# A change to a kernel

A Trainium2 kernel in Tile. Each change is traced through the code before it is run; then its result is given, and at the end why.

## The reference

~~~python
import math
import jax, jax.numpy as jnp
from jax import lax
import numpy as np
D_MODEL = 2048
BATCH = 1
SEQ = 2048
DEPTH = 1
D_MIX = D_MODEL
C_CONV = D_MIX // 2
HEAD_DIM = 64
N_HEADS = (D_MIX - C_CONV) // HEAD_DIM
N_KV = 2
GROUP = N_HEADS // N_KV
ATTN_W = N_HEADS * HEAD_DIM
KV_W = N_KV * HEAD_DIM
CONV_WIDTH = 31
WINDOW = 128
BLOCK = 128
LN_EPS = 1e-5
NEG_INF = -1e30
DEEPNORM_ALPHA = (2 * DEPTH) ** 0.25
DEEPNORM_BETA = (8 * DEPTH) ** -0.25
SPLIT_SIZES = (C_CONV, C_CONV, C_CONV, ATTN_W, KV_W, KV_W, ATTN_W)
D_IN = sum(SPLIT_SIZES)
SPLIT_POINTS = tuple(int(p) for p in np.cumsum(SPLIT_SIZES)[:-1])
kernel_name = "hybrid_conformer_conv_swa_sink_deepnorm"
def layer_norm(x, g, b):
    xf = x.astype(jnp.float32)
    mu = jnp.mean(xf, axis=-1, keepdims=True)
    var = jnp.mean(jnp.square(xf - mu), axis=-1, keepdims=True)
    y = (xf - mu) * lax.rsqrt(var + LN_EPS)
    return (y * g.astype(jnp.float32) + b.astype(jnp.float32)).astype(x.dtype)
def conformer_conv_branch(u_val, u_glu, conv_w, conv_b, ln_g, ln_b):
    h = u_val * jax.nn.sigmoid(u_glu)
    h = lax.conv_general_dilated(
        h, conv_w[:, None, :].astype(h.dtype), window_strides=(1,),
        padding=[(CONV_WIDTH - 1, 0)],
        dimension_numbers=("NWC", "WIO", "NWC"),
        feature_group_count=C_CONV) + conv_b
    h = layer_norm(h, ln_g, ln_b)
    return jax.nn.silu(h)
def swa_sink_attention(q, k, v, sinks):
    B, S, _ = q.shape
    nb = S // BLOCK
    q = q.reshape(B, nb, BLOCK, N_KV, GROUP, HEAD_DIM)
    k = k.reshape(B, nb, BLOCK, N_KV, HEAD_DIM)
    v = v.reshape(B, nb, BLOCK, N_KV, HEAD_DIM)
    pad = ((0, 0), (1, 0), (0, 0), (0, 0), (0, 0))
    kk = jnp.concatenate([jnp.pad(k, pad)[:, :-1], k], axis=2)
    vv = jnp.concatenate([jnp.pad(v, pad)[:, :-1], v], axis=2)
    scale = HEAD_DIM ** -0.5
    scores = jnp.einsum("bnqkgd,bnskd->bnkgqs", q, kk).astype(jnp.float32) * scale
    qi = jnp.arange(BLOCK)[:, None]
    si = jnp.arange(2 * BLOCK)[None, :]
    diff = qi + BLOCK - si
    band = (diff >= 0) & (diff < WINDOW)
    blk = jnp.arange(nb)[:, None, None]
    valid = band[None] & ((blk > 0) | (si >= BLOCK)[None])
    scores = jnp.where(valid[None, :, None, None], scores, NEG_INF)
    sink = sinks.astype(jnp.float32).reshape(1, 1, N_KV, GROUP, 1, 1)
    m = jnp.maximum(jnp.max(scores, axis=-1, keepdims=True), sink)
    p = jnp.exp(scores - m)
    denom = jnp.sum(p, axis=-1, keepdims=True) + jnp.exp(sink - m)
    probs = (p / denom).astype(vv.dtype)
    out = jnp.einsum("bnkgqs,bnskd->bnqkgd", probs, vv)
    return out.reshape(B, S, ATTN_W)
def hybrid_layer(x, w_in, b_in, conv_w, conv_b, conv_ln_g, conv_ln_b, sinks,
                 w_out, b_out, ln_g, ln_b):
    proj = jnp.einsum("bsd,de->bse", x, w_in) + b_in
    c_val, c_glu, c_gate, q, k, v, a_gate = jnp.split(proj, SPLIT_POINTS, axis=-1)
    y_conv = conformer_conv_branch(c_val, c_glu, conv_w, conv_b, conv_ln_g, conv_ln_b)
    y_conv = y_conv * jax.nn.silu(c_gate)
    y_attn = swa_sink_attention(q, k, v, sinks) * jax.nn.silu(a_gate)
    y = jnp.concatenate([y_conv, y_attn], axis=-1)
    y = jnp.einsum("bse,ed->bsd", y, w_out) + b_out
    return layer_norm(DEEPNORM_ALPHA * x + y, ln_g, ln_b)
def setup_inputs(seed: int = 0) -> dict:
    key = jax.random.key(seed)
    ks = jax.random.split(key, 12)
    f32 = jnp.float32
    x = jax.random.normal(ks[0], (BATCH, SEQ, D_MODEL), f32)
    w_in = jax.random.normal(ks[1], (DEPTH, D_MODEL, D_IN), f32) * D_MODEL ** -0.5
    b_in = jax.random.normal(ks[2], (DEPTH, D_IN), f32) * 0.02
    conv_w = jax.random.normal(ks[3], (DEPTH, CONV_WIDTH, C_CONV), f32) * CONV_WIDTH ** -0.5
    conv_b = jax.random.normal(ks[4], (DEPTH, C_CONV), f32) * 0.02
    conv_ln_g = 1.0 + 0.1 * jax.random.normal(ks[5], (DEPTH, C_CONV), f32)
    conv_ln_b = 0.02 * jax.random.normal(ks[6], (DEPTH, C_CONV), f32)
    sinks = 0.5 * jax.random.normal(ks[7], (DEPTH, N_HEADS), f32)
    w_out = (jax.random.normal(ks[8], (DEPTH, D_MIX, D_MODEL), f32)
             * D_MIX ** -0.5 * DEEPNORM_BETA)
    b_out = jax.random.normal(ks[9], (DEPTH, D_MODEL), f32) * 0.02
    ln_g = 1.0 + 0.1 * jax.random.normal(ks[10], (DEPTH, D_MODEL), f32)
    ln_b = 0.02 * jax.random.normal(ks[11], (DEPTH, D_MODEL), f32)
    return {"x": x, "w_in": w_in, "b_in": b_in, "conv_w": conv_w, "conv_b": conv_b,
            "conv_ln_g": conv_ln_g, "conv_ln_b": conv_ln_b, "sinks": sinks,
            "w_out": w_out, "b_out": b_out, "ln_g": ln_g, "ln_b": ln_b}
def reference(x, w_in, b_in, conv_w, conv_b, conv_ln_g, conv_ln_b, sinks,
              w_out, b_out, ln_g, ln_b):
    h = x
    for l in range(DEPTH):
        h = hybrid_layer(h, w_in[l], b_in[l], conv_w[l], conv_b[l], conv_ln_g[l],
                         conv_ln_b[l], sinks[l], w_out[l], b_out[l], ln_g[l], ln_b[l])
    return h
_drawn_inputs = setup_inputs
def setup_inputs(seed=0):
    import zlib
    import numpy as np
    out = dict(_drawn_inputs(seed))
    spreads = {}
    factors = {'b_in': 8.0,
     'conv_b': 8.0,
     'conv_ln_g': 3.658,
     'conv_ln_b': 8.0,
     'sinks': 8.0,
     'b_out': 3.325,
     'ln_b': 2.926}
    for name, (base, spread) in spreads.items():
        noise = np.random.default_rng([zlib.crc32(name.encode()), seed]).standard_normal(out[name].shape)
        drawn = base * np.exp(spread * noise) if base else spread * noise
        out[name] = __import__('jax').numpy.asarray(drawn.astype(out[name].dtype))
    for name, factor in factors.items():
        out[name] = (out[name] * factor).astype(out[name].dtype)
    return out
~~~

## The kernel

This version passes the check below. Parts that the changes do not touch are left out, as marked.

~~~python
from collections import deque
import concourse.bass as bass
import concourse.tile as tile
from concourse import mybir
from concourse.masks import make_identity, make_lower_triangular, make_upper_triangular
from concourse._compat import with_exitstack
F32 = mybir.dt.float32
F32R = mybir.dt.float32r
I32 = mybir.dt.int32
U32 = mybir.dt.uint32
AF = mybir.ActivationFunctionType
ALU = mybir.AluOpType
AX = mybir.AxisListType
P = 128
S = 2048
D = 2048
CC = 1024
NH = 16
HD = 64
TAPS = 31
EPS = 1e-5
ALPHA = 2.0 ** 0.25
NEG = -1e30
SC = 512
NCH = S // SC
# ... lines 26 to 41 stand in the diff
    nc = tc.nc
    V, A, G, T = nc.vector, nc.scalar, nc.gpsimd, nc.tensor
    ORDER = col_tiles()
    const = ctx.enter_context(tc.tile_pool(name="const", bufs=1))
    slots = ctx.enter_context(tc.tile_pool(name="slots", bufs=NSLOT))
    wraw = ctx.enter_context(tc.tile_pool(name="wraw", bufs=3))
    wspl = ctx.enter_context(tc.tile_pool(name="wspl", bufs=3))
    hpool = ctx.enter_context(tc.tile_pool(name="hpool", bufs=3))
    small = ctx.enter_context(tc.tile_pool(name="small", bufs=4))
    dram = ctx.enter_context(tc.tile_pool(name="dram", bufs=1, space=bass.MemoryType.DRAM))
# ... lines 52 to 54 left out
    ps_pt = ctx.enter_context(tc.tile_pool(name="ps_pt", bufs=1, space=bass.MemoryType.PSUM))
    ps_pv = ctx.enter_context(tc.tile_pool(name="ps_pv", bufs=1, space=bass.MemoryType.PSUM))
    queue = []
    def dma(out, in_):
        if queue:
            with tc.issue_after(queue.pop()):
                queue.append(nc.sync.dma_start(out=out, in_=in_).ins)
        else:
            queue.append(nc.sync.dma_start(out=out, in_=in_).ins)
    def slot(name, dt=F32):
        return slots.tile([P, 512], dt, tag="slot", name=name)
    def acc_bank(name):
        return ps_acc.tile([P, 512], F32, tag="acc", name=name)
    def cv_bank(name):
        return ps_cv.tile([P, 512], F32, tag="cv", name=name)
    def left_banks(name):
        return [f(f"{name}_{i}") for i, f in enumerate((acc_bank, acc_bank, cv_bank, cv_bank))]
    def score_banks(name):
        sc = ps_sc.tile([P, 2, 512], F32, tag="sc", name=f"{name}_s")
        return [sc[:, 0, :], sc[:, 1, :]]
    def right_banks(name):
        return score_banks(name) + [ps_pt.tile([P, 512], F32, tag="pt", name=f"{name}_t"),
                                    ps_pv.tile([P, 512], F32, tag="pv", name=f"{name}_v")]
    cst = const.tile([P, NCONST], F32, name="cst")
# ... lines 79 to 81 left out
    make_upper_triangular(nc, m_le, val=1.0, diag=True)
    m_gt = const.tile([P, P], F32, name="m_gt")
    make_lower_triangular(nc, m_gt, val=1.0, diag=False)
    m_jgt = const.tile([P, P], F32, name="m_jgt")
    make_upper_triangular(nc, m_jgt, val=1.0, diag=False)
    ones = const.tile([P, P], F32R, name="ones")
# ... lines 88 to 95 stand in the diff
        G.memset(t[:, 4 * P:5 * P].bitcast(F32), 0.0)
    for t in kl:
        G.memset(t.bitcast(F32), 0.0)
    vt = const.tile([P, 5, 2, P], F32R, name="vt")
    G.memset(vt.bitcast(F32), 0.0)
    def bc(t):
# ... lines 102 to 104 left out
    def copy(dst, src):
        A.activation(out=dst, in_=src, func=AF.Copy)
    def lo_part(eng, dst, src, hi):
        eng.tensor_tensor(out=dst, in0=src, in1=hi.bitcast(F32), op=ALU.subtract)
    def rsqrt_steps(v, y, tmp):
        st = [
            lambda: V.tensor_scalar(out=tmp.bitcast(I32), in0=v.bitcast(I32), scalar1=1, scalar2=None,
                                    op0=ALU.logical_shift_right),
            lambda: V.tensor_scalar(out=y.bitcast(I32), in0=tmp.bitcast(I32), scalar1=-1, scalar2=1597463007,
                                    op0=ALU.mult, op1=ALU.add),
        ]
        for _ in range(3):
            st += [
                lambda: V.tensor_tensor(out=tmp, in0=v, in1=y, op=ALU.mult),
                lambda: V.tensor_tensor(out=tmp, in0=tmp, in1=y, op=ALU.mult),
                lambda: V.tensor_scalar(out=tmp, in0=tmp, scalar1=-0.5, scalar2=1.5, op0=ALU.mult, op1=ALU.add),
                lambda: V.tensor_tensor(out=y, in0=y, in1=tmp, op=ALU.mult),
            ]
        return st
    def half_silu_parts(src, scale, bias, name):
        u, t = slot(name + "u"), slot(name + "t")
        A.activation(out=u, in_=src, func=AF.Identity, scale=scale, bias=bias)
        A.activation(out=t, in_=src, func=AF.Tanh, scale=scale, bias=bias)
        return u, t
    def silu_mul(dst, u, t):
        V.scalar_tensor_tensor(out=dst, in0=t, scalar=1.0, in1=u, op0=ALU.add, op1=ALU.mult)
    xraw = {}
    xs = {}
# ... lines 133 to 146 stand in the diff
        dma(out=cst, in_=consts)
        V.tensor_scalar(out=half[:, 0:42], in0=cst[:, O_BIN:O_BIN + 42], scalar1=0.5, scalar2=None, op0=ALU.mult)
        V.tensor_scalar(out=half[:, 42:58], in0=cst[:, O_CG:O_CG + 16], scalar1=0.5, scalar2=None, op0=ALU.mult)
        V.tensor_scalar(out=nsink, in0=cst[:, O_SK:O_SK + 16], scalar1=-1.0, scalar2=None, op0=ALU.mult)
    def load_x(c, k):
        t = xraw[c, k] = slot(f"xr{c}_{k}")
        dma(out=t, in_=xT[c, k])
    def split_x(c, k):
        t = xraw.pop((c, k))
        hi, lo = slot(f"xh{c}_{k}", F32R), slot(f"xl{c}_{k}", F32R)
# ... lines 157 to 193 stand in the diff
        lo_part(V, lo, src, hi)
    def mean_bcast(key, name):
        hi, lo = st.pop(key)
        ps = cv_bank(name)
        T.matmul(ps, ones, hi, start=True, stop=False)
# ... lines 199 to 210 stand in the diff
                if j == 0:
                    st["vsum"] = q
                else:
                    s = slot(f"vsum{c}_{j}")
                    G.tensor_tensor(out=s, in0=st["vsum"], in1=q, op=ALU.add)
# ... lines 216 to 238 stand in the diff
            for i in range(2):
                qs = st["q", 2 * r + i][kv]
                o = sc[:, kv * 2 + i, :]
                T.matmul(o, qs[:, b * P:(b + 1) * P], ks[kv][:, b * P:b * P + 256], start=True, stop=False)
                T.matmul(o, qs[:, b * P:(b + 1) * P], kl[kv][:, b * P:b * P + 256], start=False, stop=True)
        pr = slot(f"pr{c}_{r}_{b}")
        p3 = pr.rearrange("p (u j) -> p u j", u=4)
# ... lines 246 to 250 left out
        sm = small.tile([P, 5, 4], F32, tag="sm", name=f"sm{c}_{r}_{b}")
        V.tensor_reduce(out=sm[:, 0, :], in_=p3, op=ALU.max, axis=AX.X)
        V.scalar_tensor_tensor(out=sm[:, 1, :], in0=sm[:, 0, :], scalar=-(HD ** -0.5), in1=nsink[:, 4 * r:4 * r + 4],
                               op0=ALU.mult, op1=ALU.min)
        V.tensor_tensor(out=sm[:, 2, :], in0=sm[:, 1, :], in1=cst[:, O_SK + 4 * r:O_SK + 4 * r + 4], op=ALU.add)
        for u in range(4):
            A.activation(out=p3[:, u, :], in_=p3[:, u, :], func=AF.Exp, scale=HD ** -0.5, bias=sm[:, 1, u:u + 1],
                         accum_out=sm[:, 3, u:u + 1])
# ... lines 259 to 265 stand in the diff
        pt = ps_pt.tile([P, 4, P], F32, tag="pt", name=f"pt{c}_{r}_{b}")
        for u in range(4):
            T.transpose(out=pt[:, u, :], in_=pr[:, u * P:(u + 1) * P], identity=ident)
        res = []
        for n, m in (("c", m_le), ("u", m_gt)):
            raw = slot(f"pm{n}{c}_{r}_{b}")
            hi, lo = slot(f"ph{n}{c}_{r}_{b}", F32R), slot(f"pl{n}{c}_{r}_{b}", F32R)
# ... lines 273 to 277 left out
    def att_values(c, r, b):
        res = st.pop(("pm", r, b))
        pv = ps_pv.tile([P, 2, 256], F32, tag="pv", name=f"pv{c}_{r}_{b}")
        for kv in range(2):
            mv = slice(kv * 256, kv * 256 + 256)
            mm = []
            for n, (hi, lo) in enumerate(res):
                v = vt[:, b + 1 - n]
                mm.append((pv[:, kv, :], v[:, kv, :], hi[:, mv]))
                mm.append((pv[0:HD, kv, :], v[:, kv, 0:HD], lo[:, mv]))
            mm = [mm[0], mm[1], mm[3], mm[2]]
# ... lines 289 to 307 stand in the diff
            u = st["u"] = slot(f"gu{c}_{j}")
            A.activation(out=u, in_=ps, func=AF.Identity, scale=0.5, bias=bh)
# ... lines 310 to 320 stand in the diff
            for kv in range(2):
                rows = slice(kv * HD, (kv + 1) * HD)
                for dst in (rows, slice((1 - kv) * HD, (2 - kv) * HD)):
                    A.activation(out=ks[kv][dst, P:5 * P], in_=ps[rows], func=AF.Identity, bias=b1[rows])
                V.scalar_tensor_tensor(out=kl[kv][rows, P:5 * P], in0=ps[rows], scalar=b1[rows],
                                       in1=ks[kv][rows, P:5 * P].bitcast(F32), op0=ALU.add, op1=ALU.subtract)
        elif kind == "q":
            st["q", j] = [slot(f"q{kv}_{c}_{j}", F32R) for kv in range(2)]
            for kv in range(2):
                qs = st["q", j][kv]
                rows, other = slice(kv * HD, (kv + 1) * HD), slice((1 - kv) * HD, (2 - kv) * HD)
                A.activation(out=qs[rows], in_=ps[rows], func=AF.Identity, bias=b1[rows])
                V.scalar_tensor_tensor(out=qs[other], in0=ps[rows], scalar=b1[rows], in1=qs[rows].bitcast(F32),
                                       op0=ALU.add, op1=ALU.subtract)
        elif kind == "v":
            raw = slot(f"vraw{c}")
            A.activation(out=raw, in_=ps, func=AF.Identity, bias=b1)
            copy(vt[:, 0], vt[:, 4].bitcast(F32))
            pt = ps_pt.tile([P, 4, P], F32, tag="pt", name=f"vT{c}")
            for b in range(NB):
                T.transpose(out=pt[:, b, :], in_=raw[:, b * P:(b + 1) * P], identity=ident)
            for kv in range(2):
                src = pt[:, :, kv * HD:(kv + 1) * HD]
# ... lines 344 to 353 stand in the diff
        return t
    def load_xn(c, s, d):
        t = st["zx", c, s, d] = slot(f"xn{c}_{s}_{d}")
        r = c * SC + s * P
        dma(out=t, in_=x[r:r + P, d * 512:(d + 1) * 512])
    def scale_xn(c, s, d, bo):
        t = st["zx", c, s, d]
        V.scalar_tensor_tensor(out=t, in0=t, scalar=ALPHA, in1=bo, op0=ALU.mult, op1=ALU.add)
# ... lines 362 to 365 left out
        V.bn_stats(out=st["bn", c, s][:, d, :], in_=z)
# ... lines 367 to 373 left out
    def add(a, b):
        V.tensor_tensor(out=a, in0=a, in1=b, op=ALU.add)
    def evac_out(blk, i, dp, tp):
        ps = st["banks", dp][tp]
# ... lines 378 to 393 left out
        elif i == 4:
            add(st["zx", *c21], ps)
            z_done(*c21)
        elif i == 5:
            add(st["zx", *c12], ps)
            add(st["zx", *c22], ps)
# ... lines 400 to 458 stand in the diff
        w = small.tile([P, 4, 4], F32, tag="w", name=f"w{c}_{ss[0]}")
        for k, s in enumerate(ss):
            V.bn_aggr(out=mv[:, k, :], in_=st["bn", c, s])
        V.tensor_scalar(out=w[:, 0, 0:n], in0=mv[:, 0:n, 1], scalar1=EPS, scalar2=None, op0=ALU.add)
        for f in rsqrt_steps(w[:, 0, 0:n], w[:, 1, 0:n], w[:, 2, 0:n]):
            f()
# ... lines 465 to 471 left out
        V.scalar_tensor_tensor(out=z, in0=z, scalar=mean, in1=st["g", d], op0=ALU.subtract, op1=ALU.mult)
        V.scalar_tensor_tensor(out=z, in0=z, scalar=rstd, in1=st["b", d], op0=ALU.mult, op1=ALU.add)
    def store(c, s, d):
        r = c * SC + s * P
        dma(out=out[r:r + P, d * 512:(d + 1) * 512], in_=st.pop(("z", c, s, d)))
    def out_norm(c):
        units = [(d, s) for d in range(4) for s in range(4)]
        def first():
            norm_small(c, range(4))
            load_gb(c, 0)
            for d, s in units[:2]:
                load_z(c, s, d)
        def fin(n):
            def f():
                if n + 2 < 16:
                    d, s = units[n + 2]
                    load_z(c, s, d)
                if n < 16:
                    d, s = units[n]
                    if s == 0 and d < 3:
                        load_gb(c, d + 1)
                    norm_unit(c, s, d)
                if n >= 2:
                    d, s = units[n - 2]
# ... lines 496 to 511 stand in the diff
        whole = slice(0, 1024)
        if s[0] == "first":
            return [(whole, w_first[s[2]])]
        if s[0] == "in":
# ... lines 516 to 527 stand in the diff
        t = raws[n] = wraw.tile([P, 1024], F32, tag="raw", name=f"wr{n}")
        for cols, src in w_src(n):
            for i in range(parts):
                w = slice(i * 1024 // parts, (i + 1) * 1024 // parts) if parts > 1 else cols
# ... lines 532 to 541 stand in the diff
            dma(out=t.bitcast(F32), in_=lo_src(n))
    def split_w(n, parts=1):
        if n > TAIL or n in splits:
            return
        t = raws[n]
        hi = wspl.tile([P, 1024], F32R, tag="wh", name=f"wh{n}")
        lo = los[n] if has_lo(n) else wspl.tile([P, 1024], F32R, tag="wl", name=f"wl{n}")
# ... lines 549 to 554 left out
        splits[n] = ((hi[:, 0:512], hi[:, 512:1024]), (lo[:, 0:512], lo[:, 512:1024]))
    def tail_w(n):
        raw, hi, lo = ([slot(f"w{x}{n}_{i}", F32 if x == "r" else F32R) for i in range(2)] for x in "rhl")
        src = w_src(n)[0][1]
# ... lines 559 to 563 left out
        splits[n] = (hi, lo)
        def split():
            for r, h, l in zip(raw, hi, lo):
                copy(h, r)
                if not has_lo(n):
                    lo_part(G, l, r, h)
        st["tailw", n] = split
    att = {}
    def at(n, *what):
# ... lines 573 to 620 stand in the diff
        v, y, tmp, nmu = (w[:, k:k + 1] for k in range(4))
        mean = mv[:, 0:1]
        V.bn_aggr(out=mv, in_=st["bn", c, s])
        V.tensor_scalar(out=v, in0=mv[:, 1:2], scalar1=EPS, scalar2=None, op0=ALU.add)
        V.tensor_scalar(out=nmu, in0=mean, scalar1=-1.0, scalar2=None, op0=ALU.mult)
        for f in rsqrt_steps(v, y, tmp)[:2]:
# ... lines 627 to 631 left out
        V.scalar_tensor_tensor(out=tmp, in0=v, scalar=y, in1=y, op0=ALU.mult, op1=ALU.mult)
        V.tensor_scalar(out=nmu, in0=tmp, scalar1=0.375, scalar2=-1.25, op0=ALU.mult, op1=ALU.add)
        V.tensor_scalar(out=tmp, in0=tmp, scalar1=nmu, scalar2=1.875, op0=ALU.mult, op1=ALU.add)
        V.tensor_tensor(out=y, in0=y, in1=tmp, op=ALU.mult)
        V.scalar_tensor_tensor(out=tmp, in0=v, scalar=y, in1=y, op0=ALU.mult, op1=ALU.mult)
        V.tensor_scalar(out=tmp, in0=tmp, scalar1=-0.5, scalar2=1.5, op0=ALU.mult, op1=ALU.add)
        V.tensor_tensor(out=y, in0=y, in1=tmp, op=ALU.mult)
# ... lines 639 to 642 left out
        A.activation(out=z[3], in_=z[3], func=AF.Identity, scale=y)
        G.tensor_tensor(out=z[3], in0=z[3], in1=st["b", 3], op=ALU.add)
# ... lines 645 to 649 left out
    load_x(0, 1)
    list(w0)
    load_x(0, 2)
    load_x(0, 3)
    list(load_w(1))
    load_consts()
# ... lines 656 to 661 stand in the diff
        c = s[1]
        for when, f in later:
            if when <= n:
                f()
        later[:] = [x for x in later if x[0] > n]
        if c == 0 and s[0] == "first":
# ... lines 668 to 688 left out
        if s[0] in ("first", "last"):
            p = s[2]
            hi, lo = splits[n]
# ... lines 692 to 695 left out
            for t in range(4):
                for kk in range(2):
                    k = 2 * p + kk
                    xh, xl = xs[c, k]
                    if s[0] == "first":
                        h, l = (w[kk][:, t * P:(t + 1) * P] for w in (hi, lo))
                    else:
                        h, l = (w[t // 2][:, t % 2 * 256 + kk * P:t % 2 * 256 + kk * P + P] for w in (hi, lo))
                    mm3(st["acc"][t], h, l, xh, xl, k == 0, k == KT - 1)
            if p == 7 and s[0] == "first":
                for t in (2, 3, 1, 0):
# ... lines 707 to 716 stand in the diff
            if hf == 0:
                ps = acc_bank(f"in{c}_{t}")
            for k in range(8):
                xh, xl = xs[c, hf * 8 + k]
                cols = slice(k % 4 * P, (k % 4 + 1) * P)
# ... lines 722 to 730 stand in the diff
                if p == 0:
                    st["bo", d] = bcast_row(b_out, dp + d, f"bo{blk}_{i}_{dp}_{d}")
                else:
                    scale_xn(2 * blk + h, p - 1, dp + d, st["bo", d])
                load_xn(2 * blk + h, p, dp + d)
# ... lines 736 to 738 left out
            for f, *args in late:
                f(*args)
            late = []
            if p == 3 and not tail:
                late = [(scale_xn, 2 * blk + h, 3, dp + d, st["bo", d]) for h, d in NEW.get(i, ())]
# ... lines 744 to 756 stand in the diff
                st["tailw", n + 4]()
                if n == TAIL - 1:
# ... lines 759 to 765 stand in the diff
                    evac_out(blk, i, dp, tp)
                    tail_norm(3, tp)
        if n < TAIL:
            raws.pop(n, None)
            splits.pop(n, None)
            los.pop(n, None)
# ... lines 772 to 781 stand in the diff
def _layout(i):
    import numpy as np
    x = i["x"][0]
    xT = x.T.reshape(KT, P, NCH, SC).transpose(2, 0, 1, 3)
    def head_pair(base, j):
        return list(range(base + 64 * j, base + 64 * j + 64)) + list(range(base + 64 * (j + 8), base + 64 * (j + 8) + 64))
    start = {"cval": 0, "cglu": 1024, "cgate": 2048, "k": 4096, "v": 4224}
    cols = []
    for kind, j in col_tiles():
        if kind in ("q", "ag"):
# ... lines 792 to 794 left out
    cols = np.array(cols)
    w = i["w_in"][0][:, cols]
    w_first = w[:, :4 * P].reshape(8, 2, P, 4, P).transpose(0, 2, 1, 3, 4).reshape(8, P, 1024)
    w_in = w[:, 4 * P:].reshape(2, 8, P, 38, P).transpose(3, 0, 2, 1, 4).reshape(38, 2, P, 1024)
    rows = []
    for j in range(8):
        rows += head_pair(CC, j)
    rows = np.array(rows + list(range(CC)))
    w_out = i["w_out"][0][rows].reshape(8, 2, P, 4, 512).transpose(3, 0, 2, 1, 4).reshape(4, 8, P, 1024)
    sinks = i["sinks"][0]
    order = [2 * r + p + 8 * kv for r in range(4) for kv in range(2) for p in range(2)]
# ... lines 806 to 811 left out
        np.broadcast_to(sinks[order], (P, NH))], axis=1)
# ... lines 813 to 822 left out
    arrays, args = {}, []
# ... lines 824 to 832 left out
~~~

## The check

Each version is built for the chip and then run in the instruction-level simulator with its race detector on. The run must end, and the outputs must be finite and agree with the reference within bounds. A version can fail by a data race, a semaphore race, a deadlock, NaN or inf, wrong values, a read of memory that it has not written, or a refusal by the build. The simulator fills memory that was never written with NaN and refuses most reads of bytes that still belong to an earlier tile. Tile gives a tile its slot at its first write; tiles of one tag take their slots in the order in which the code first writes them, while other ready work may be reordered; a deadlock over slots is found when the kernel is built.

## Change 1, to the kernel above

~~~diff
--- before.py
+++ after.py
@@ -26,16 +26,15 @@
 NB = SC // P
 KT = D // P
 NSLOT = 69
-PRODS = (1, 2, 6, 5, 3, 7, 4)
+PRODS = {"gate": (1, 2, 5, 6, 3, 7, 4), "out": (1, 2, 6, 5, 3, 7, 4)}
 O_BIN, O_CW, O_CB, O_CG, O_CBE, O_SK = 0, 42, 42 + 248, 298, 306, 314
 NCONST = 330
 def col_tiles():
     order = [("k", 0), ("v", 0), ("cval", 0), ("cglu", 0)]
-    for r, convs in enumerate(((1, 2), (3,), (4, 5), (6, 7))):
-        order += [("ag", 2 * r), ("ag", 2 * r + 1), ("q", 2 * r), ("q", 2 * r + 1)]
-        for j in convs:
-            order += [("cval", j), ("cglu", j)]
-    order += [("cgate", j) for j in range(8)]
+    order += [("q", j) for j in range(4)] + [("cval", 1), ("cglu", 1)] + [("q", j) for j in range(4, 8)]
+    for j in range(2, 8):
+        order += [("cval", j), ("cglu", j)]
+    order += [("ag", j) for j in range(8)] + [("cgate", j) for j in range(8)]
     return order
 @with_exitstack
 def hybrid_layer_kernel(ctx, tc, x, xT, w_first, w_in, w_out, consts, b_out, ln_g, ln_b, out):
@@ -88,8 +87,6 @@
     G.memset(ones.bitcast(F32), 1.0 / CC)
     negc = const.tile([P, 1], F32, name="negc")
     G.memset(negc, NEG)
-    carry = const.tile([P, 8, 30], F32, name="carry")
-    G.memset(carry, 0.0)
     ks = [const.tile([P, 5 * P], F32R, name=f"ks{kv}") for kv in range(2)]
     kl = [const.tile([P, 5 * P], F32R, name=f"kl{kv}") for kv in range(2)]
     for t in ks:
@@ -133,14 +130,16 @@
     yr = {}
     yraw = {}
     yc = {}
-    bg = deque()
+    tq = deque()
+    cq = deque()
     later = []
     st = {}
     def run_bg(n):
-        for _ in range(min(n, len(bg))):
-            bg.popleft()()
-    def run_all():
-        run_bg(len(bg))
+        for _ in range(n):
+            if tq:
+                tq.popleft()()
+            else:
+                next(convs)
     half = const.tile([P, 42 + 16], F32, name="half")
     nsink = const.tile([P, 16], F32, name="nsink")
     def load_consts():
@@ -157,37 +156,44 @@
         copy(hi, t)
         lo_part(V, lo, t, hi)
         xs[c, k] = (hi, lo)
-    def conv_steps(c, j, h):
-        def wt(t):
-            return cst[:, O_CW + j * TAPS + t:O_CW + j * TAPS + t + 1]
-        r = {}
-        def first():
-            r[0] = cv_bank(f"cv0_{c}_{j}")
-            V.tensor_scalar(out=r[0], in0=h[:, 0:SC], scalar1=wt(0), scalar2=cst[:, O_CB + j:O_CB + j + 1],
-                            op0=ALU.mult, op1=ALU.add)
-        def second():
-            r[1] = cv_bank(f"cv1_{c}_{j}")
-            V.tensor_scalar(out=r[1], in0=h[:, 1:1 + SC], scalar1=wt(1), scalar2=None, op0=ALU.mult)
-        def tap(t):
-            def f():
-                a = r[t % 2]
-                o = a
-                if t == TAPS - 2:
-                    o = r["tmp"] = slot(f"cvt_{c}_{j}")
-                V.scalar_tensor_tensor(out=o, in0=h[:, t:t + SC], scalar=wt(t), in1=a, op0=ALU.mult, op1=ALU.add)
-            return f
-        def last():
-            a = st["conv", j] = slot(f"conv{c}_{j}")
-            V.tensor_tensor(out=a, in0=r["tmp"], in1=r[0], op=ALU.add)
-            if j == 0:
-                st["csum"] = a
-            else:
+    hd = [dram.tile([P, 30 + S], F32, tag=f"hd{j}", name=f"hd{j}") for j in range(8)]
+    def load_h(c, j):
+        h = hpool.tile([P, SC + 30], F32, tag="h", name=f"h{c}_{j}")
+        dma(out=h, in_=hd[j][:, c * SC:c * SC + SC + 30])
+        return h
+    def conv_pump():
+        ahead = None
+        while True:
+            if not (ahead or cq):
+                yield
+                continue
+            if not ahead:
+                ahead = (*cq[0], load_h(*cq.popleft()))
+                n = st["n"]
+                while st["n"] < n + 2:
+                    yield
+            c, j, h = ahead; print("CV", c, j, st["n"])
+            ahead = (*cq[0], load_h(*cq.popleft())) if cq else None
+            acc = cv_bank(f"cv{c}_{j}")
+            a = st["conv", c, j] = slot(f"conv{c}_{j}")
+            for t in range(TAPS):
+                w, x_ = cst[:, O_CW + j * TAPS + t:O_CW + j * TAPS + t + 1], h[:, t:t + SC]
+                if t == 0:
+                    V.tensor_scalar(out=acc, in0=x_, scalar1=w, scalar2=cst[:, O_CB + j:O_CB + j + 1],
+                                    op0=ALU.mult, op1=ALU.add)
+                else:
+                    V.scalar_tensor_tensor(out=a if t == TAPS - 1 else acc, in0=x_, scalar=w, in1=acc,
+                                           op0=ALU.mult, op1=ALU.add)
+                yield
+            if j:
                 s = slot(f"csum{c}_{j}")
                 G.tensor_tensor(out=s, in0=st["csum"], in1=a, op=ALU.add)
-                st["csum"] = s
+                a = s
+            st["csum"] = a
             if j == 7:
-                split_sum("csplit", st["csum"], f"cs{c}")
-        return [first, second] + [tap(t) for t in range(2, TAPS)] + [last]
+                split_sum("csplit", a, f"cs{c}")
+                later.append((st["n"] + 3, lambda c=c: conv_mean(c)))
+    convs = conv_pump()
     def split_sum(key, src, name):
         hi, lo = st[key] = slot(name + "h", F32R), slot(name + "l", F32R)
         copy(hi, src)
@@ -199,12 +205,13 @@
         T.matmul(ps, ones, lo, start=False, stop=True)
         return ps
     def conv_mean(c):
+        print("MEAN", c, st["n"]);pass
         ps = mean_bcast("csplit", f"mu{c}")
         mu = slot(f"mus{c}")
         copy(mu, ps)
         def sub(j):
             def f():
-                a = st["conv", j]
+                a = st["conv", c, j]
                 V.tensor_tensor(out=a, in0=a, in1=mu, op=ALU.subtract)
                 q = slot(f"sq{c}_{j}")
                 A.activation(out=q, in_=a, func=AF.Square)
@@ -216,23 +223,23 @@
                     st["vsum"] = s
                 if j == 7:
                     split_sum("vsplit", st["vsum"], f"vs{c}")
+                    later.append((st["n"] + 3, lambda: conv_var(c)))
             return f
-        bg.extend(sub(j) for j in range(8))
+        tq.extend(sub(j) for j in range(8))
     def conv_var(c):
         ps = mean_bcast("vsplit", f"var{c}")
         v, y, tmp = slot(f"v{c}"), slot(f"rstd{c}"), slot(f"nt{c}")
         V.tensor_scalar(out=v, in0=ps, scalar1=EPS, scalar2=None, op0=ALU.add)
-        bg.extend(rsqrt_steps(v, y, tmp))
+        tq.extend(rsqrt_steps(v, y, tmp))
         def fin(j):
             def f():
-                a = st["conv", j]
+                a = st.pop(("conv", c, j))
                 V.tensor_tensor(out=a, in0=a, in1=y, op=ALU.mult)
                 u, t = half_silu_parts(a, half[:, 42 + j:43 + j], half[:, 50 + j:51 + j], f"cn{c}_{j}")
                 silu_mul(u, u, t)
-                V.tensor_tensor(out=u, in0=u, in1=st["gate", j], op=ALU.mult)
-                store_y(c, 8 + j, u)
+                store_later(od[c, 8 + j], u, 3)
             return f
-        st["fins"] = [fin(j) for j in range(8)]
+        tq.extend(fin(j) for j in range(8))
     def att_scores(c, r, b):
         sc = ps_sc.tile([P, 4, 256], F32, tag="sc", name=f"sc{c}_{r}_{b}")
         for kv in range(2):
@@ -259,7 +266,8 @@
         A.activation(out=sm[:, 4, :], in_=sm[:, 2, :], func=AF.Exp)
         V.tensor_tensor(out=sm[:, 3, :], in0=sm[:, 3, :], in1=sm[:, 4, :], op=ALU.add)
         V.reciprocal(out=sm[:, 0, :], in_=sm[:, 3, :])
-        V.tensor_tensor(out=p3, in0=p3, in1=sm[:, 0, :].unsqueeze(2).broadcast_to([P, 4, P]), op=ALU.mult)
+        for u in range(4):
+            A.activation(out=p3[:, u, :], in_=p3[:, u, :], func=AF.Copy, scale=sm[:, 0, u:u + 1])
         st["p", r, b] = pr
     def att_transpose(c, r, b):
         pr = st.pop(("p", r, b))
@@ -289,19 +297,20 @@
             for n, (o, l, m) in enumerate(mm):
                 T.matmul(o, l, m, start=(n == 0), stop=(n == len(mm) - 1))
         o = small.tile([P, 2, P], F32, tag="o", name=f"o{c}_{r}_{b}")
-        of = o.rearrange("p i q -> p (i q)")
         cols = slice(b * P, (b + 1) * P)
+        if b == 0:
+            for i in range(2):
+                yr[c, 2 * r + i] = slot(f"ya{c}_{2 * r + i}")
         for kv in range(2):
             rows, other = slice(kv * HD, (kv + 1) * HD), slice((1 - kv) * HD, (2 - kv) * HD)
-            copy(of[rows], pv[other, kv, :])
-            V.tensor_tensor(out=of[rows], in0=of[rows], in1=pv[rows, kv, :], op=ALU.add)
-        for i in range(2):
-            e = 2 * r + i
-            if b == 0:
-                yr[c, e] = slot(f"ya{c}_{e}")
-            V.tensor_tensor(out=yr[c, e][:, cols], in0=o[:, i, :], in1=st["ag", e][:, cols], op=ALU.mult)
-            if b == NB - 1:
-                store_y(c, e, yr.pop((c, e)))
+            copy(o[rows].rearrange("p i q -> p (i q)"), pv[other, kv, :])
+            for i in range(2):
+                V.tensor_tensor(out=yr[c, 2 * r + i][rows, cols], in0=o[rows, i, :],
+                                in1=pv[rows, kv, i * P:i * P + P], op=ALU.add)
+        if b == NB - 1:
+            for i in range(2):
+                e = 2 * r + i
+                store_later(od[c, e], yr.pop((c, e)), 3)
     def evac_in(c, t, kind, j, ps):
         b1, bh = bin_col(t), half[:, t:t + 1]
         if kind == "cval":
@@ -310,11 +319,10 @@
         elif kind == "cglu":
             g = slot(f"gt{c}_{j}")
             A.activation(out=g, in_=ps, func=AF.Tanh, scale=0.5, bias=bh)
-            h = hpool.tile([P, SC + 30], F32, tag="h", name=f"h{c}_{j}")
-            G.tensor_copy(out=h[:, 0:30], in_=carry[:, j, :])
-            silu_mul(h[:, 30:30 + SC], st["u"], g)
-            G.tensor_copy(out=carry[:, j, :], in_=h[:, SC:SC + 30])
-            bg.extend(conv_steps(c, j, h))
+            u = st["u"]
+            silu_mul(u, u, g)
+            store_later(hd[j][:, 30 + c * SC:30 + c * SC + SC], u)
+            later.append((st["n"] + 3, lambda: cq.append((c, j))))
         elif kind == "k":
             for t in (*ks, *kl):
                 copy(t[:, 0:P], t[:, 4 * P:5 * P].bitcast(F32))
@@ -344,10 +352,6 @@
                 hi, lo = vt[:, 1:5, kv, 0:HD], vt[:, 1:5, kv, HD:P]
                 copy(hi, src)
                 V.tensor_tensor(out=lo, in0=src, in1=hi.bitcast(F32), op=ALU.subtract)
-        else:
-            u, g = half_silu_parts(ps, 0.5, bh, f"{kind}{c}_{j}")
-            silu_mul(u, u, g)
-            st["ag" if kind == "ag" else "gate", j] = u
     def bcast_row(src, d, name):
         t = slot(name)
         dma(out=t, in_=src[d * 512:(d + 1) * 512].partition_broadcast(P))
@@ -400,59 +404,106 @@
         else:
             add(st["zx", *c12], ps)
             z_done(*c12)
+    def evac_gate(blk, i, dp, tp, ps):
+        j = dp * 4 + tp
+        if i in (1, 5):
+            t = st["U" if i == 1 else "W", j] = slot(f"g{i}_{blk}_{j}")
+            copy(t, ps)
+            return
+        u = st["U", j]
+        if i in (2, 3):
+            z = slot(f"g{i}_{blk}_{j}")
+            V.tensor_tensor(out=z, in0=u, in1=ps, op=ALU.add)
+            if i == 3:
+                add(z, st["W", j])
+            gate_done(2 * blk, 8 * (i == 3) + j, z)
+            return
+        add(u, ps)
+        if i == 7:
+            w = st.pop(("W", j))
+            add(w, u)
+            gate_done(2 * blk + 1, 8 + j, w)
+        elif i == 4:
+            gate_done(2 * blk + 1, j, st.pop(("U", j)))
+    def gate_done(c, e, z):
+        bh = half[:, 26 + e:27 + e]
+        t, o = slot(f"gt{c}_{e}"), slot(f"go{c}_{e}")
+        A.activation(out=t, in_=z, func=AF.Tanh, scale=0.5, bias=bh)
+        A.activation(out=z, in_=z, func=AF.Identity, scale=0.5, bias=bh)
+        dma(out=o, in_=od[c, e]); print("GD", c, e, st["n"])
+        def f():
+            silu_mul(z, z, t)
+            V.tensor_tensor(out=z, in0=z, in1=o, op=ALU.mult)
+            store_y(c, e, z)
+        later.append((st["n"] + 1, f))
     NEW = {1: ((0, 0),), 6: ((0, 2),), 5: ((1, 2),), 7: ((1, 0),)}
     yd = {(c, e): dram.tile([P, 512], F32, tag=f"y{c}_{e}", name=f"yd{c}_{e}") for c in range(NCH) for e in range(16)}
+    od = {(c, e): dram.tile([P, 512], F32, tag=f"o{c}_{e}", name=f"od{c}_{e}") for c in range(NCH) for e in range(16)}
     zd = {}
     def store_later(dst, src, wait=2):
         later.append((st["n"] + wait, lambda: dma(out=dst, in_=src)))
     def store_y(c, e, t):
         store_later(yd[c, e], t, 3)
-    TAKES = {1: ((0, 0),), 2: ((0, 8),), 6: ((1, 0), (1, 8), (0, 0)), 7: ((0, 0), (1, 0)), 4: ((1, 8),),
-             5: ((1, 0), (1, 8)), 3: ((0, 8), (0, 0))}
-    def load_y(blk, i, k):
-        r = yraw[blk, i, k] = []
-        for h, e in TAKES[i]:
-            t = slot(f"yr{blk}_{i}_{k}_{len(r)}")
-            dma(out=t, in_=yd[2 * blk + h, e + k])
+    TAKES = {"out": {1: ((0, 0),), 2: ((0, 8),), 6: ((1, 0), (1, 8), (0, 0)), 7: ((0, 0), (1, 0)), 4: ((1, 8),),
+                     5: ((1, 0), (1, 8)), 3: ((0, 8), (0, 0))},
+             "gate": {1: ((0, 0),), 2: ((0, 8),), 5: ((1, 0), (1, 8)), 6: ((0, 0),), 3: ((0, 8),),
+                      7: ((0, 0), (1, 0)), 4: ((1, 8),)}}
+    OPS = {"out": {6: (ALU.add, ALU.subtract), 7: (ALU.subtract,), 5: (ALU.add,), 3: (ALU.add, ALU.subtract)},
+           "gate": {5: (ALU.add,), 6: (ALU.subtract,), 3: (ALU.subtract,), 7: (ALU.subtract,)}}
+    def load_y(what, blk, i, k):
+        r = yraw[what, blk, i, k] = []
+        for h, e in TAKES[what][i]:
+            t = slot(f"yr{what}{blk}_{i}_{k}_{len(r)}")
+            dma(out=t, in_=yd[2 * blk + h, e + k] if what == "out" else xT[2 * blk + h, e + k])
             r.append(t)
-    def gen_y(blk, i, k):
-        t, *more = yraw.pop((blk, i, k))
-        ops = {6: (ALU.add, ALU.subtract), 7: (ALU.subtract,), 5: (ALU.add,), 3: (ALU.add, ALU.subtract)}.get(i, ())
+    def gen_y(what, blk, i, k):
+        t, *more = yraw.pop((what, blk, i, k))
         if i == 3:
             more.append(st.pop(("S", k)))
-        for op, b in zip(ops, more):
+        if what == "gate" and i == 6:
+            t, more = st["S", k], [t]
+        for op, b in zip(OPS[what].get(i, ()), more):
             V.tensor_tensor(out=t, in0=t, in1=b, op=op)
         if i == 5:
             st["S", k] = t
-        hi, lo = yc[blk, i, k] = slot(f"yh{blk}_{i}_{k}", F32R), slot(f"yl{blk}_{i}_{k}", F32R)
+        hi, lo = yc[what, blk, i, k] = [slot(f"y{x}{what}{blk}_{i}_{k}", F32R) for x in "hl"]
         copy(hi, t)
         lo_part(V, lo, t, hi)
-    pieces = [(dp, p) for dp in range(2) for p in range(4)]
-    tsum = {(i, *q): dram.tile([P, 1024], F32, tag=f"T{i}_{q}", name=f"T{i}_{q[0]}_{q[1]}")
+    pieces = [(what, dp, p) for what in ("gate", "out") for dp in range(2) for p in range(4)]
+    tsum = {(i, *q): dram.tile([P, 1024], F32, tag=f"T{i}_{q}", name=f"T{i}_{q[0]}{q[1]}_{q[2]}")
             for i in (5, 6, 7, 4) for q in pieces}
-    olo = {(i, *q): dram.tile([P, 1024], F32, tag=f"O{i}_{q}", name=f"O{i}_{q[0]}_{q[1]}")
-           for i in range(1, 8) for q in pieces if q[1] % 2 == 0}
-    wlo = [dram.tile([P, 1024], F32, tag=f"wlo{n}", name=f"wlo{n}") for n in range(84)]
-    def tsum_load(dp, p, kk):
+    olo = {(i, *q): dram.tile([P, 1024], F32, tag=f"O{i}_{q}", name=f"O{i}_{q[0]}{q[1]}_{q[2]}")
+           for i in range(1, 8) for q in pieces if q[2] % 2 == 0}
+    wlo = [dram.tile([P, 1024], F32, tag=f"wlo{n}", name=f"wlo{n}") for n in range(52)]
+    def quarter(what, dp, p, a, b):
+        if what == "out":
+            return [(slice(0, 1024), w_out[dp + 2 * b, p + 4 * a])]
+        return [(slice(t * 256, t * 256 + 256), w_in[22 + 8 * b + 4 * dp + t, a][:, p * 256:p * 256 + 256])
+                for t in range(4)]
+    def tsum_load(what, dp, p, kk):
         w = slice(kk * 512, kk * 512 + 512)
-        b = st["tb", dp, p, kk] = [slot(f"tb{dp}_{p}_{kk}_{n}") for n in range(4)]
-        for t, (d, q) in zip(b, ((dp, p), (dp + 2, p), (dp, 4 + p), (dp + 2, 4 + p))):
-            dma(out=t, in_=w_out[d, q][:, w])
-    def tsum_part(dp, p, kk, i):
+        b = st["tb", what, dp, p, kk] = [slot(f"tb{what}{dp}_{p}_{kk}_{n}") for n in range(4)]
+        for t, (u, v) in zip(b, ((0, 0), (0, 1), (1, 0), (1, 1))):
+            for cols, src in quarter(what, dp, p, u, v):
+                if what == "out":
+                    dma(out=t, in_=src[:, w])
+                elif w.start <= cols.start < w.stop:
+                    dma(out=t[:, cols.start - w.start:cols.stop - w.start], in_=src)
+    def tsum_part(what, dp, p, kk, i):
         w = slice(kk * 512, kk * 512 + 512)
-        b11, b12, b21, b22 = st["tb", dp, p, kk]
+        b11, b12, b21, b22 = st["tb", what, dp, p, kk]
         t = {1: b11, 2: b21, 3: b22, 5: b11, 7: b12, 6: b22, 4: b21}[i]
         ab = {5: (b12, b11), 7: (b22, b12), 6: (b22, b11), 4: (b21, b22)}.get(i)
         if ab:
             G.tensor_tensor(out=t, in0=ab[0], in1=ab[1], op=ALU.subtract)
-            store_later(tsum[i, dp, p][:, w], t, 4)
+            store_later(tsum[i, what, dp, p][:, w], t, 4)
         if p % 2 == 0:
-            hi, lo = slot(f"th{dp}_{p}_{kk}_{i}", F32R), slot(f"tl{dp}_{p}_{kk}_{i}", F32R)
+            hi, lo = slot(f"th{what}{dp}_{p}_{kk}_{i}", F32R), slot(f"tl{what}{dp}_{p}_{kk}_{i}", F32R)
             copy(hi, t)
             lo_part(G, lo, t, hi)
-            store_later(olo[i, dp, p][:, w], lo.bitcast(F32), 4)
+            store_later(olo[i, what, dp, p][:, w], lo.bitcast(F32), 4)
         if i == 4:
-            st.pop(("tb", dp, p, kk))
+            st.pop(("tb", what, dp, p, kk))
     def norm_small(c, ss):
         n = len(ss)
         mv = small.tile([P, 4, 2], F32, tag="mv", name=f"mv{c}_{ss[0]}")
@@ -496,16 +547,17 @@
                     store(c, s, d)
             return f
         return [first] + [fin(n) for n in range(18)]
-    PER = 84
+    PER = 52
     steps = []
     for c in range(NCH):
         steps += [("first", c, p) for p in range(8)]
-        steps += [("in", c, t, *ORDER[t], hf) for t in range(4, 38) for hf in range(2)]
+        steps += [("in", c, t, *ORDER[t], hf) for t in range(4, 22) for hf in range(2)]
         steps += [("last", c, p) for p in range(8)]
     OUT0 = len(steps)
-    prods = [(blk, i) for blk in range(2) for i in PRODS]
-    steps += [("out", blk, i, dp, p) for blk, i in prods for dp in range(2) for p in range(4)]
+    prods = [(what, blk, i) for what in ("gate", "out") for blk in range(2) for i in PRODS[what]]
+    steps += [(*q, dp, p) for q in prods for dp in range(2) for p in range(4)]
     TAIL = len(steps) - 4
+    strassen = ("gate", "out")
     raws, splits, los = {}, {}, {}
     def w_src(n):
         s = steps[n]
@@ -516,12 +568,12 @@
             return [(whole, w_in[s[2] - 4, s[5]])]
         if s[0] == "last":
             p = s[2]
-            return [(slice(t * 256, t * 256 + 256), w_in[34 + t, p // 4][:, p % 4 * 256:p % 4 * 256 + 256])
+            return [(slice(t * 256, t * 256 + 256), w_in[18 + t, p // 4][:, p % 4 * 256:p % 4 * 256 + 256])
                     for t in range(4)]
-        _, _, i, dp, p = s
+        what, _, i, dp, p = s
         if i in (1, 2, 3):
-            return [(whole, w_out[dp + (2 if i == 3 else 0), p + (0 if i == 1 else 4)])]
-        return [(whole, tsum[i, dp, p])]
+            return quarter(what, dp, p, i != 1, i == 3)
+        return [(whole, tsum[i, what, dp, p])]
     def load_w(n, parts=1):
         if n >= len(steps) or n in raws or n > TAIL:
             return
@@ -532,10 +584,10 @@
                 dma(out=t[:, w], in_=src[:, w] if parts > 1 else src)
                 yield
     def has_lo(n):
-        return n >= PER and (steps[n][0] != "out" or steps[n][4] % 2 == 0)
+        return n >= PER and (steps[n][0] not in strassen or steps[n][4] % 2 == 0)
     def lo_src(n):
         s = steps[n]
-        return olo[s[2:]] if s[0] == "out" else wlo[n % PER]
+        return olo[s[2], s[0], s[3], s[4]] if s[0] in strassen else wlo[n % PER]
     def load_lo(n):
         if PER <= n <= TAIL and n not in los and has_lo(n):
             t = los[n] = wspl.tile([P, 1024], F32R, tag="wl", name=f"wl{n}")
@@ -573,48 +625,56 @@
         att.setdefault(n, []).append(what)
     for c in range(NCH):
         base = c * PER
-        for r in range(4):
-            t0 = base + 2 * ORDER.index(("q", 2 * r + 1)) + 3
-            gap = (4, 3, 4, 2)[r]
-            for b in range(NB):
-                for k, f in enumerate((att_scores, att_transpose, att_values)):
-                    at(t0 + gap * b + (0, 3, 6)[k], f, c, r, b)
-        at(base + 76, run_all)
-        at(base + 78, conv_mean, c)
-        at(base + 80, run_all)
-        at(base + 82, conv_var, c)
+        for m in range(16):
+            for k, f in enumerate((att_scores, att_transpose, att_values)):
+                at(base + 13 + 3 * m // 2 + (0, 3, 6)[k], f, c, m // 4, m % 4)
         for p in range(8):
             for k in (2 * p, 2 * p + 1):
                 if c + 1 < NCH:
-                    at(base + 77 + p, load_x, c + 1, k)
-                    at(base + 78 + p, split_x, c + 1, k)
+                    at(base + 45 + p, load_x, c + 1, k)
+                    at(base + 46 + p, split_x, c + 1, k)
                 elif p < 4:
-                    at(base + 78 + p, load_y, 0, PRODS[0], k)
-                    at(base + 79 + p, gen_y, 0, PRODS[0], k)
-    for j in range(16):
-        job = (j // 8, j // 2 % 4, j % 2)
-        n = PER + 10 + 14 * j
+                    at(base + 46 + p, load_y, *prods[0], k)
+                    at(base + 47 + p, gen_y, *prods[0], k)
+    for j in range(32):
+        job = (("gate", "out")[j // 16], j // 8 % 2, j // 2 % 4, j % 2)
+        n = 10 + 6 * j
         at(n, tsum_load, *job)
         for k, i in enumerate((1, 2, 3, 5, 7, 6, 4)):
-            at(n + 3 + k, tsum_part, *job, i)
-    for m, (blk, i) in enumerate(prods[1:]):
+            at(n + 2 + k // 2, tsum_part, *job, i)
+    for m, q in enumerate(prods[1:]):
         for k in range(8):
-            at(OUT0 + 8 * m + k - (k > 0), load_y, blk, i, k)
-            at(OUT0 + 8 * m + k, gen_y, blk, i, k)
+            at(OUT0 + 8 * m + k - (k > 0), load_y, *q, k)
+            at(OUT0 + 8 * m + k, gen_y, *q, k)
     ps = None
     def mm3(o, lh, ll, mh, ml, start, stop):
         T.matmul(o, lh, mh, start=start, stop=False)
         T.matmul(o, lh, ml, start=False, stop=False)
         T.matmul(o, ll, mh, start=False, stop=stop)
     def out_mm(n, tps):
-        _, blk, i, dp, p = steps[n]
+        what, blk, i, dp, p = steps[n]
         hi, lo = splits[n]
         for kk in range(2):
-            yh, yl = yc[blk, i, 2 * p + kk]
+            yh, yl = yc[what, blk, i, 2 * p + kk]
             for tp in tps:
                 cols = slice(tp * P, (tp + 1) * P)
                 mm3(st["banks", dp][tp], yh[:, cols], yl[:, cols], hi[kk], lo[kk],
                     p == 0 and kk == 0, p == 3 and kk == 1)
+    def gate_mm(n, tps):
+        what, blk, i, dp, p = steps[n]
+        for tp in tps:
+            for kk in range(2):
+                yh, yl = yc[what, blk, i, 2 * p + kk]
+                h, l = (w[tp // 2][:, tp % 2 * 256 + kk * P:tp % 2 * 256 + kk * P + P] for w in splits[n])
+                mm3(st["banks", dp][tp], h, l, yh, yl, p == 0 and kk == 0, p == 3 and kk == 1)
+    def gate_banks(name):
+        n = st["turn"] = (st.get("turn", -1) + 1) % 3
+        def side(k):
+            return (score_banks(f"{name}{k}") if k == 0 else
+                    [ps_pt.tile([P, 512], F32, tag="pt", name=f"{name}_t"),
+                     ps_pv.tile([P, 512], F32, tag="pv", name=f"{name}_v")] if k == 1 else
+                    [acc_bank(f"{name}_{i}") for i in range(2)])
+        return side((0, 2, 1)[n]) + side((1, 0, 2)[n])
     def tail_norm(c, s):
         mv = small.tile([P, 2], F32, tag="tmv", name=f"tmv{s}")
         w = small.tile([P, 4], F32, tag="tw", name=f"tw{s}")
@@ -656,6 +716,10 @@
     split_x(0, 0)
     split_w(0, 2)
     split_x(0, 1)
+    zero = small.tile([P, 30], F32, tag="zero", name="zero", bufs=1)
+    G.memset(zero, 0.0)
+    for j in range(8):
+        dma(out=hd[j][:, 0:30], in_=zero)
     late = []
     for n, s in enumerate(steps):
         st["n"] = n
@@ -707,10 +771,8 @@
                     evac_in(c, t, *ORDER[t], st["acc"][t])
             elif p == 7:
                 for t in range(4):
-                    evac_in(c, 38 + t, *ORDER[38 + t], st["acc"][t])
-                run_all()
-                bg.extend(st["fins"])
-            run_bg(2)
+                    evac_in(c, 22 + t, *ORDER[22 + t], st["acc"][t])
+            run_bg(5)
         elif s[0] == "in":
             _, c, t, kind, j, hf = s
             hi, lo = splits[n]
@@ -722,9 +784,24 @@
                 mm3(ps, hi[k // 4][:, cols], lo[k // 4][:, cols], xh, xl, hf == 0 and k == 0, hf == 1 and k == 7)
             if hf == 1:
                 evac_in(c, t, kind, j, ps)
-            run_bg(5)
+            run_bg(4 if 13 <= n % PER < 42 else 5)
+        elif s[0] == "gate":
+            _, blk, i, dp, p = s
+            if p == 0:
+                st["banks", dp] = gate_banks(f"gate{blk}_{i}_{dp}")
+            gate_mm(n, range(4))
+            for f, *args in late:
+                f(*args)
+            late = []
+            if p == 3:
+                for tp in range(2):
+                    evac_gate(blk, i, dp, tp, st["banks", dp][tp])
+                late = [(evac_gate, blk, i, dp, tp, st["banks", dp][tp]) for tp in (2, 3)]
+            run_bg(3)
         else:
             _, blk, i, dp, p = s
+            if i == 1 and dp == 0 and p == 0 and blk == 0:
+                assert not cq and not tq
             if p == 0:
                 st["banks", dp] = (left_banks if dp else right_banks)(f"out{blk}_{i}_{dp}")
             for h, d in NEW.get(i, ()):
@@ -744,13 +821,13 @@
                 late += [(evac_out, blk, i, dp, tp) for tp in range(4)]
             if dp == 0 and p == 0:
                 if i == 7:
-                    bg.extend(out_norm(2 * blk))
+                    tq.extend(out_norm(2 * blk))
                 elif i == 1 and blk == 1:
-                    bg.extend(out_norm(1))
+                    tq.extend(out_norm(1))
             if i == 4 and dp == 0:
                 for q in range(2):
                     add(st["zx", 2 * blk + 1, p, q], st.pop(("U", q, p)))
-            run_bg(3 if blk == 1 and i == 4 or len(bg) > 20 else 1)
+            run_bg(3 if blk == 1 and i == 4 or len(tq) > 20 else 1)
             if TAIL - 6 <= n < TAIL - 3:
                 tail_w(n + 7)
             if TAIL - 3 <= n < TAIL:
@@ -759,7 +836,7 @@
                     for d in range(4):
                         load_gb(3, d)
             if n == len(steps) - 1:
-                run_all()
+                run_bg(len(tq))
                 for tp in range(4):
                     for m in range(TAIL, TAIL + 4):
                         out_mm(m, (tp,))
@@ -772,10 +849,10 @@
             if s[0] == "last":
                 for kk in range(2):
                     xs.pop((c, 2 * s[2] + kk))
-            elif s[0] == "out" and dp:
+            elif s[0] in strassen and dp:
                 for kk in range(2):
-                    yc.pop((blk, i, 2 * p + kk))
-    run_bg(len(bg))
+                    yc.pop((s[0], blk, i, 2 * p + kk))
+    run_bg(len(tq))
     for _, f in later:
         f()
 _ARRAYS = ["x", "xT", "w_first", "w_in", "w_out", "consts", "b_out", "ln_g", "ln_b"]
~~~

### Trace

1. Hunks in order.
 - PRODS becomes a dict. `col_tiles` reorders to k, v, c0, q0-3, c1, q4-7, c2-7, then ag and cgate. `carry` goes.
 - `bg` becomes `tq` (short steps) and `cq` (conv jobs). `run_bg(n)` makes n calls, `tq` first, else `next(convs)`.
 - `conv_steps` becomes the generator `conv_pump`: DRAM `hd[j]` [128, 30+2048], tag "h" tiles (3 bufs), one "cv" bank.
 - `conv_mean`/`conv_var` are scheduled through `later`; `fin` stores to DRAM `od[c, 8+j]`.
 - Softmax scaling moves to ScalarE. Attention results go to `od[c, e]`.
 - `evac_in` stores h to `hd`; the gate branch goes.
 - New `evac_gate`, `gate_done`, `gate_mm`, `gate_banks`; load_y, gen_y, tsum and olo gain a "what" key.
 - PER 84 to 52, OUT0 = 208, 14 gate products of 8 steps, then out. The `at` schedules, the `run_bg` rates and the tail change.

2. Column order. Indices: k 0, v 1, cval0 2, cglu0 3, q0-3 at 4-7, c1 at 8-9, q4-7 at 10-13, c2 at 14-15, c3 16-17, c4 18-19, c5 20-21, c6 22-23, c7 24-25, ag 26-33, cgate 34-41. The "in" steps cover tiles 4..21 and "last" covers 22..25. `w_in[18 + t]` is tile 22+t; the gate's `w_in[22 + ...]` starts at tile 26, and `half[:, 26 + e]` matches. 8+36+8 = 52 = PER. Closed by these sums.

3. hd. `dma(out=hd[j][:, 0:30], in_=zero)` writes the left edge. `store_later(hd...)` is due at n+2 and `cq.append((c, j))` at n+3, so `load_h` is issued after the store for the same columns. Columns c*512 to c*512+542 are the previous chunk's last 30 plus this chunk's. Written before read.

4. Conv arithmetic. Tap 0 multiplies and adds the bias; the last tap writes `a`. The sums run c0..c7. SBUF input with a PSUM accumulator is at most one PSUM tensor input, which VectorE may take. `st["conv", c, j]` is keyed by chunk, since chunks now overlap. No fault there.

5. Question: is `od` always written before `gate_done` reads it? It reads with `dma(out=o, in_=od[c, e])` at evacuation. The only writer of rows e >= 8 is `fin`, through `store_later(od[c, 8 + j], u, 3)`, three steps after the pump reaches it. Nothing in `gate_done` waits for that store to have been issued, so pump timing decides.

6. Rates per chunk. "first" and "last": 16 steps of 5 = 80. "in": n%52 = 8..12 and 42..43 give 7*5 = 35; 13..41 gives 29*4 = 116. Total 231 calls. Work per chunk: 8 convs * 31 yields = 248, plus 8 `sub`, 14 rsqrt steps (2+3*4) and 8 `fin` = 278. The pump falls behind 47 calls a chunk, before any idle time. Gate steps give 3.

7. First trips. cglu0 evacuates at n=7, so its job is queued at 10; `while st["n"] < n + 2` idles until 12. Conv 0 runs 12..19. cglu1 (tile 9) evacuates at 19, is queued at 22, and runs from 24 to 31. cglu2 (tile 15) evacuates at 31, is queued at 34, starts at 36 with `cq` empty (c3 arrives at 38), so `ahead` is None. Its taps: 24 by n=41, 29 at 42, 31 at 43. Then conv 3 is loaded at 43 and waits until 45.

8. From 45 the queue feeds continuously. c4 is queued at 42, c5 at 46, c6 and c7 at 54. Conv (0,7) ends at n=78, by which time (1,0) (queued at 62) and (1,1) (74) are waiting; the backlog only grows afterwards. So calls from 45 equal work done.
 Calls: 45..51 give 35, plus 3*231 = 728 by the end of n=207.
 Work through the last tap of conv (3,7): chunk 0 convs 3..7 = 155, its 30 short steps, chunks 1 and 2 = 556, chunk 3 = 248; total 989.
 Remaining 261, at 3 a step, is 87 steps: the last tap falls at n=294.

9. Last chunk. At n=295 the generator resumes, runs `split_sum` and schedules `conv_mean(3)` at 298. Eight subs take 298, 299 and two calls of 300. `conv_var(3)` is due at 303. The 14 rsqrt steps take 303..306 (12) and two calls of 307; the third call of 307 is fin(0). Fins 1-3 run at 308, 4-6 at 309, 7 at 310. The stores of `od[3, 8+j]` are issued at 310 (j=0), 311 (1-3), 312 (4-6), 313 (7).

10. Reader. Gate products (1, 2, 5, 6, 3, 7, 4): blk 1, i=7 is product 12, steps 208+96 = 304..311. `elif`-style branch `if i == 7:` calls `gate_done(2 * blk + 1, 8 + j, w)`, that is chunk 3. With dp=0, p=3 is n=307, and tp 0 and 1 run right there, ahead of that step's `run_bg(3)`. So `dma(out=o, in_=od[3, 8])` and `od[3, 9]` are issued at 307, while their stores come at 310 and 311. `od[3, 10]` and `[3, 11]` are read at 308, also before 311; `od[3, 12]`, `[3, 13]` at 311 against 312.

11. Can dependency tracking rescue it? Tile tracks orders from the traced sequence: a read traced first is not ordered after a later write; the write instead is held behind it. `od[3, 8]` is its own tag with a single writer, so the bytes have never been written. No printed line fills `od`. Left-out lines 668 to 688 lie in this step loop; every printed `run_bg` call was counted.

12. Check the other readers. Chunk 2 conv work ends at 155+30+556 = 741 calls, about n=212, and its read (i=3, product 11) is near 299: fine. Chunk 1 ends at 463 calls, near n=148, against 251: fine. Attention rows are stored well before gate product 2 of each block, since base 156's last `att_values` is at 156+13+22+6 = 197. Only chunk 3's conv rows fail.

13. The assert `assert not cq and not tq` at n=320 holds: the last fin is at 310. So the guard proves the queue empty for "out" and does not cover the gate reads at 307.

14. Remaining places. `gate_banks` rotates three pairs of banks, two per turn. The side tuples for n=0 are (0, 1), n=1 (2, 0), n=2 (1, 2): consecutive turns reuse one pair, but as new tiles of the same tags. GpSimd work takes only SBUF slots. `A.activation(... scale=sm[...])` is a per-partition SBUF scale, legal. The slot total cannot be formed from printed lines.

15. Weighing: the certain fault is the load of `od[3, 8..]` traced before its only write; the order is fixed in Python and holds on every schedule. It should surface as a read of never-written memory; were it only caught downstream it would be NaN. Slot pressure in the gate phase is a possible, unproved alternative.

Verdict before the run: it reads memory that it has not written, or goes out of bounds (chance of passing: 7 in 100).

### Result

The version produced NaN or inf.

~~~text
NonfiniteError: od3_8_253 has 65536 nan elements, 100%
~~~

## Trying a fix

Steps 8 to 10 found it: `od3_8` in the message is `od[3, 8]`, loaded at 307 and stored at 310, so all 128 × 512 = 65536 elements are NaN. The repair must drain chunk 3's convolution sooner; raising the gate phase's `run_bg(3)` leaves the earlier phases alone.

~~~diff
--- before.py
+++ after.py
@@ -798,5 +798,5 @@
                     evac_gate(blk, i, dp, tp, st["banks", dp][tp])
                 late = [(evac_gate, blk, i, dp, tp, st["banks", dp][tp]) for tp in (2, 3)]
-            run_bg(3)
+            run_bg(4)
         else:
             _, blk, i, dp, p = s
~~~

The remaining 261 calls now end at step 273. The mean follows at 276, the variance at 280, the last `fin` at 285 and its store at 288, all before the first load at 307. Chunk 3's normalization now overlaps gate products 2 and 5, where the `S` and `U` tiles are live. A rough count stays near 62 of 69 slots, but unprinted lines leave some deadlock risk. Chance of passing: 77 in 100.

The patched version passed the check.

The pass confirms that the faster drain puts every store of chunk 3's rows ahead of its read; the patched version was not run on a chip. The patch cures this schedule and gives up no part of the change. It still relies on counted calls: in `gate_done` nothing ties the load to a finished `fin`. The word "must" in the try is too strong: putting each load off until its store has been traced would also remove this fault. The slot estimate was not measured; the pass shows only that no deadlock arose.

## Why change 1 failed

The deciding rule is that the writer must be traced before its reader: Tile orders accesses as traced, so nothing puts a later store before an earlier load. The order of the store and the load comes from the code. A chip would multiply by whatever that DRAM held, so it is harmed too (not run). The earlier kernel had no `od`: it kept gates in `st["gate", j]`.

The trace in hindsight. Steps 9 and 10 decided it. Recounted, 231, 278, 989, 261 and 294 hold. In step 8, "the backlog only grows afterwards" is false: the backlog also falls between arrivals, and it drains once the last jobs are queued at 210. The count needs only that the pump is never idle from 45 to the last tap, and that holds.

Step 12 is false in two dates, because it leaves out the waits before `conv_mean` and `conv_var`. In the failing version "about n=212" should be 218 for the last `fin` of chunk 2, and "near n=148" should be 153 for chunk 1. Both still precede their reads at 299 and 251.

Step 10 misses `od[3, 15]`, read at 312 and stored at 313. Step 15 and the verdict name the wrong class: the result is NaN or inf, and the message reports it on `od3_8` itself, not downstream.

Step 11 rested partly on left-out lines; the message settles that nothing there fills the tile. Step 14's slot doubt is settled for the patched version, which differs only in one rate and passed. The failing version was built and ran as far as the NaN, so no deadlock over slots stopped its build.

To carry over. When a producer is drained by a per-step budget and its result goes through DRAM, count the calls to each store and check that it is traced before the load of the same tile. Where each chunk leaves the drain further behind, as here, look at the last chunk first.
